# A change to a kernel

A Trainium2 kernel in raw Bass. Each change is traced through the code before it is run; then its result is given, and at the end why.

## The inputs

From the reference program:

~~~python
D_MODEL = 1024
BATCH = 1
SEQ = 256
DEPTH = 1
GRID_W = 64
CTX_LEN = 256
MIX_W = D_MODEL
F_GROUPS = 4
F_DIM = D_MODEL // 8
FOURIER_W = F_GROUPS * F_DIM
GDN_HEADS = 4
GDN_DK = D_MODEL // 8
GDN_DV = D_MODEL // 8
QK_W = GDN_HEADS * GDN_DK
V_W = GDN_HEADS * GDN_DV
IN_W = FOURIER_W + 2 * QK_W + 2 * V_W + 4 * GDN_HEADS
SHORT_CONV = 3
CHUNK = 64
D_FF = ((8 * D_MODEL // 3 + 127) // 128) * 128
EPS = 1e-6
DEPTH_2 = 2
Q_BLOCK = 128
ROPE_BASE = 10000.0
RET_HEADS = 4
RET_DK = 128
RET_DV = 256
RET_QK = RET_HEADS * RET_DK
RET_V = RET_HEADS * RET_DV
LRU_WIDTH = D_MODEL
LRU_BLOCKS = 8
LRU_BW = LRU_WIDTH // LRU_BLOCKS
CONV_W = 4
LRU_C = 8.0
FOX_HEADS = 8
FOX_DH = 128
FOX_W = FOX_HEADS * FOX_DH
D_FF_2 = 4 * D_MODEL
N_BRANCH = 3
SPLITS = (RET_QK, RET_QK, RET_V, RET_V, LRU_WIDTH, LRU_WIDTH, FOX_W, FOX_W, FOX_W, FOX_HEADS, N_BRANCH * D_MODEL)
D_IN = 2 * RET_QK + 2 * RET_V + 2 * LRU_WIDTH + 3 * FOX_W + FOX_HEADS + N_BRANCH * D_MODEL
def setup_inputs(seed=0):
    out = dict(first_inputs(seed))
    for name, value in second_inputs(seed + 1).items():
        if name != "x":
            out[name + "_2"] = value
    return out
def setup_inputs(seed=0):
    import zlib
    import numpy as np
    out = dict(_drawn_inputs(seed))
    spreads = {}
    factors = {'c_ctx': 3.913, 'conv_b_2': 3.066, 'lru_b_a_2': 38.095, 'lru_b_x_2': 8.0, 'ctx': 2.678}
    for name, (base, spread) in spreads.items():
        noise = np.random.default_rng([zlib.crc32(name.encode()), seed]).standard_normal(out[name].shape)
        drawn = base * np.exp(spread * noise) if base else spread * noise
        out[name] = jnp.asarray(drawn.astype(out[name].dtype))
    for name, factor in factors.items():
        out[name] = (out[name] * factor).astype(out[name].dtype)
    return out
~~~

## The kernel

This version passes the check below. Parts that the changes do not touch are left out, as marked.

~~~python
import math
from contextlib import ExitStack
import numpy as np
import concourse.bass as bass
from concourse import mybir
P = 128
D = 1024
KT = D // P
T = 256
TT = T // P
EPS = 1e-6
CH = 2048
# ... lines 13 to 15 left out
GRID_W = 64
ROWS = T // GRID_W
HEADS = 4
MLP_B = 4096 // P
LRU_C = 8.0
N_Q, N_KV, N_UZ = 0, 2, 6
N_OUT1, N_UP, N_DOWN = 10, 14, 36
N_LAYER = 47
(L_FQK, L_FV, L_RQK, L_RV, L_LX, L_RG, L_FOXO, L_LY, L_LRU, L_G2, L_RETO, L_G0, L_LRUO, L_G1, L_WOUT, L_MLP) = (
    0, 8, 12, 16, 20, 24, 28, 32, 36, 37, 41, 45, 49, 53, 57, 61)
# ... lines 26 to 28 left out
LAYER_CH = 93
# ... lines 30 to 48 left out
C_ID, C_TRIU, C_ONES, C_OMEAN = 0, 128, 256, 384
N_COMMON = 512
A_TRIL, A_STR, A_LVL, A_CC, A_SC, A_CL, A_SL = 0, 128, 384, 384 + 14 * 128, 384 + 15 * 128, 384 + 16 * 128, 384 + 16 * 128 + 512
# ... lines 52 to 54 left out
N_CU = max(N_CA, N_CB)
# ... lines 56 to 64 left out
def build_program(nc, io, layers=LAYERS):
    f32, f32r = mybir.dt.float32, mybir.dt.float32r
    ALU, ACT, AX = mybir.AluOpType, mybir.ActivationFunctionType, mybir.AxisListType.X
# ... lines 68 to 71 left out
    with ctx:
# ... lines 73 to 90 left out
        F = [room(8192) for _ in range(4)]
# ... lines 92 to 98 left out
        cu = new("consts_stage", [P, N_CU])
# ... lines 100 to 114 left out
        sm = new("smalls", [P, 12, 32])
        room((64 - place[0]) % 256)
        A = [room(8192) for _ in range(7)]
        assert (A[0] - F[0]) % 256 == 0
        print_left = 229344 - place[0]
        ident, triu, ones, omean = (cc[:, o:o + P] for o in (C_ID, C_TRIU, C_ONES, C_OMEAN))
        ps = ctx.enter_context(nc.psum_tensor("ps", [P, 8, 512], f32))
        sems = {}
        def S(name):
            if name not in sems:
                sems[name] = ctx.enter_context(nc.semaphore(name))
            return sems[name]
# ... lines 127 to 129 left out
        class Order:
            def __init__(self, eng, name):
                self.eng, self.sem, self.n = eng, S(name), 0
            def mark(self, ins):
                ins.then_inc(self.sem, 1)
                self.n = self.n + 1
# ... lines 136 to 138 left out
        def bc(ap, n):
            ap = ap.unsqueeze(len(ap.shape))
            return ap.to_broadcast(list(ap.shape[:-1]) + [n])
        def bmid(ap, n):
            ap = ap.unsqueeze(1)
            return ap.to_broadcast([ap.shape[0], n, ap.shape[2]])
        def flat(ap):
            s = ap.shape
            return ap if len(s) == 2 else ap.rearrange("p a b -> p (a b)") if len(s) == 3 else ap.rearrange("p a b c -> p (a b c)")
# ... lines 148 to 153 left out
        uz = at("uz", [P, 8, T], A[3])
        y_kv = at("y_kv", [P, 8, 2, T], A[4])
        y_q = at("y_q", [P, 4, T], A[6])
        th_kv = at("th_kv", [P, 8, 2, T], A[0])
        th_q = at("th_q", [P, 4, T], A[0] + 16384)
        k_tok = at("k_tok", [P, 4, 4, P], F[0])
        v_tok = at("v_tok", [P, 4, 4, P], F[1])
        q_tok = at("q_tok", [P, 2, 4, P], F[2])
        sq_kq = at("sq_kq", [P, 16, P], A[0])
        sq_q = at("sq_q", [P, 8, P], A[1])
        kT = at("kT", [P, 4, 4, P], A[1])
        qT = at("qT", [P, 2, 4, P], F[2] + 4096)
        attnT = at("attnT", [P, 2, 2, 4, P], A[2])
        U = at("U", [P, 2, 4, 4, P], A[4])
        Bm = at("Bm", [P, 4, 4, P], A[0])
# ... lines 169 to 171 left out
        X = at("X", [P, 4, 4, 64], F[3])
        dec = at("dec", [P, 2, 4, P], F[3])
        dem = at("dem", [P, 2, 4, P], F[3] + 4096)
        St = at("state", [P, 2, 4, P], A[0])
        o_tok = at("o_tok", [P, 2, 4, P], A[0] + 4096)
# ... lines 177 to 203 left out
        s01 = at("s01", [P, 2 * KT, T], A[0])
# ... lines 205 to 214 left out
        fox_s = at("fox_s", [P, 8, 384], A[4])
# ... lines 216 to 222 stand in the diff
            return o if o <= L_LRU else o - 1
        LAYER_J = 80
# ... lines 225 to 260 left out
        def _(pe):
            mm, tr = nc.tensor.matmul, nc.tensor.transpose
# ... lines 263 to 274 left out
            def feat_chunk(wp, bank, s, ready=None):
# ... lines 276 to 321 left out
            def job(fn, n0, j0, count, s, strict=False):
                def four(i, m):
                    for c in range(m):
                        begin(i + (n0 + c), i + (j0 + c), strict and isinstance(i, int) and i + c == 0)
                        fn((n0 + c) % 2, (j0 + c) % 2, s).then_inc(S("chunk_done"), 1)
                if count >= 8:
                    if strict:
                        four(0, 4)
                        with pe.Fori(1, count // 4) as i:
                            four(i * 4, 4)
                    else:
                        with pe.Fori(0, count // 4) as i:
                            four(i * 4, 4)
                    if count % 4:
                        four(count // 4 * 4, count % 4)
                else:
                    four(0, count)
# ... lines 339 to 351 left out
                    last.then_inc(S("norm_ms"), 1)
# ... lines 353 to 359 stand in the diff
                first, n, bank = [x for x in ADA_BATCH if x[0] <= i < x[0] + x[1]][0]
                j = i - first
                for c in range(2):
                    pe.wait_ge(S(f"ada_loaded{c}"), 16 * (i + 1))
                    for k in range(KT):
                        strip = k % 4 * 32
                        last = mm(ps[strip:strip + 32, bank, c * T:(c + 1) * T], cs_wide[:, k, 32 - 3 * j:64 - 3 * j],
                                  ada_raw[:, c, k * T:(k + 1) * T], start=j == 0 and c == 0 and k < 4,
                                  stop=j == n - 1 and k >= 4, skip_group_check=True)
                    last.then_inc(S("ada_used"), 1)
            def ada_tr(b):
                first, n, bank = ADA_BATCH[b]
                r = 0 if 2 * first + ADA_FIRST < 24 else 2
                pe.wait_ge(S("ada_rows"), b + 1)
                for c in range(4):
                    last = mm(ps[:, bank, c * 8:c * 8 + n], rows[:, c * P:(c + 1) * P], sel[:, r:r + 3 * n - 2:3], start=True, stop=True)
                last.then_inc(S("ada_cols"), 1)
# ... lines 377 to 407 left out
            for c in range(4):
# ... lines 409 to 421 left out
                feat_chunk(n % 2, bank, 0).then_inc(S("chunk_done"), 1)
# ... lines 423 to 455 stand in the diff
            for t in range(4):
                mm(ps[:, 7, t * 8:t * 8 + 4], triu, g_[:, t, 0:4], start=True, stop=True)
                mm(ps[:, 7, t * 8 + 4:t * 8 + 8], tril, g_[:, t, 4:8], start=True, stop=True)
                last = mm(ps[:, 7, 32 + t * 8:32 + t * 8 + 8], ones, g_[:, t, :], start=True, stop=True)
# ... lines 460 to 468 stand in the diff
                    bank = MAT_BANK[e % 2]
                    if e > 1:
                        pe.wait_ge(S("mat_ev"), e - 1)
                    for h in range(HEADS):
                        mm(ps[:, bank, h * P:(h + 1) * P], kT[:, t, h, :], kT[:, t, h, :], start=True, stop=True)
                    if t >= 2:
                        for h in range(HEADS):
                            mm(ps[:, bank + 1, h * P:(h + 1) * P], kT[:, t, h, :], qT[:, t - 2, h, :], start=True, stop=True)
                    for h in range(HEADS):
                        col = d * 4 + h
# ... lines 479 to 486 stand in the diff
                    pcol, rcol = (0, 1) if d == 0 else (1, 0)
                    def half(ap, which):
                        return ap.rearrange("p (g two s) -> p g two s", two=2, s=size)[:, :, which, :]
                    if lvl == 6:
# ... lines 491 to 504 left out
                    for g in range(4):
                        if lvl > 0:
                            pe.wait_ge(S("inv_u"), d * 28 + (lvl - 1) * 4 + g + 1)
                        for h in range(HEADS):
                            for r in (0, 64):
# ... lines 510 to 519 stand in the diff
                        for h in range(HEADS):
# ... lines 521 to 524 left out
                    for g in range(4):
                        pe.wait_ge(S("inv_t"), d * 20 + (lvl - 1) * 4 + g + 1)
                        for h in range(HEADS):
                            for r in (0, 64):
                                last = mm(ps[r:r + 64, 4 + g, h * 64:(h + 1) * 64], Tm[r:r + 64, g, h, :],
# ... lines 530 to 535 stand in the diff
                    e = st * 2 + d
                    t = (st if d == 0 else [1, 0, 3, 2][st])
                    if st > 0:
                        pe.wait_ge(S("scan_s"), e - 1)
                    for h in range(HEADS):
                        last = mm(ps[:, 4 + d, h * P:(h + 1) * P], kT[:, t, h, :], St[:, d, h, :], start=True, stop=True)
                    if t >= 2:
                        if st == 3:
                            pe.wait_ge(S("scan_o"), 2 * (d + 1))
# ... lines 545 to 551 stand in the diff
                    pe.wait_ge(S("scan_r"), e + 1)
# ... lines 553 to 559 stand in the diff
                    pe.wait_ge(S("scan_v"), e + 1)
                    for h in range(HEADS):
                        last = mm(ps[:, 4 + d, h * P:(h + 1) * P], k_tok[:, t, h, :], v2[:, d, h, :], start=True, stop=True)
                    if st >= 2:
                        pe.wait_ge(S("scan_o"), (st - 2) * 4 + d * 1 + 1)
# ... lines 565 to 573 stand in the diff
            for g in range(4):
# ... lines 575 to 598 left out
            pe.wait_ge(S("evicted"), J_OUT1)
            for c in range(4):
                begin(N_OUT1 + c, None)
                feat_chunk((N_OUT1 + c) % 2, c, 1).then_inc(S("chunk_done"), 1)
# ... lines 603 to 612 stand in the diff
                    pe.wait_ge(S("lo_ready"), i + (N_UP + c + 1))
                    pe.wait_ge(S("evicted"), J_UP if first else i + (J_UP + c - 3))
# ... lines 615 to 621 left out
            down = [(i // FB, i % FB, N_DOWN + i // 16, i % 16) for i in range(KT * FB)]
# ... lines 623 to 630 stand in the diff
                    pe.wait_ge(S("evicted"), J_UP + 19)
                if o == 2 and k == 0:
                    pe.wait_ge(S("evicted"), J_DOWN)
# ... lines 634 to 639 left out
                elif o % 2 == 1 and k == FB - 1:
                    last.then_inc(S("down_done"), 1)
# ... lines 642 to 653 stand in the diff
                        more = {"ready": ready} if c == 0 and ready is not None else {}
                        fn((n0 + off + c) % 2, (j0 + JL(off) + c) % 2, src, **more).then_inc(S("chunk_done"), 1)
                        if c < len(after) and after[c]:
                            after[c]()
                nlf = sm[:, 1, 0:16].rearrange("p (t h) -> p t h", t=2)
                def ff_rows():
                    pe.wait_ge(S("sw_wide"), 2 + L)
                    pe.wait_ge(S("ff_h"), L + 1)
# ... lines 662 to 665 left out
                def cum():
# ... lines 667 to 669 left out
                    mm(ps[:, 7, 24:32], triu, nlf[:, 1, :], start=False, stop=True).then_inc(S("cum_mm"), 1)
# ... lines 671 to 726 left out
                def ret_tr():
# ... lines 728 to 730 left out
                    for b in range(8):
                        for t in range(2):
                            last = tr(ps[:, 4 + b // 2, b % 2 * T + t * P:b % 2 * T + t * P + P],
                                      o_[:, t, b // 2, b % 2 * P:b % 2 * P + P], ident)
# ... lines 735 to 741 stand in the diff
                group(tok_chunk, L_RV, 1, [None, lambda: fox_tr(0), lambda: fox_tr(4), fox_out])
                group(feat_chunk, L_LX, 1, [rope])
                group(feat_chunk, L_RG, 1, [ret_scores, None, None, ret_out])
                group(feat_chunk, L_FOXO, 0, ready=ar + 2)
# ... lines 746 to 750 left out
                for b in (4, 5, 6, 7, 0, 1, 2, 3, 8, 9, 10, 11, 12, 13, 14, 15):
                    if b == 2:
                        pe.wait_ge(S("evicted"), j0 + JL(L_LRU))
# ... lines 754 to 764 left out
                for c in range(4):
# ... lines 766 to 769 left out
                    else:
# ... lines 771 to 779 stand in the diff
                    if hf == 0:
                        begin(n, j)
                        mod_chunk(n % 2, j % 2, 1, 4 + 2 * L).then_inc(S("chunk_done"), 1)
                        job(feat_chunk, n + 1, j + 1, 3, 1)
# ... lines 784 to 788 left out
                    for c in range(8):
                        begin(n + 8 + c, None)
                        deep_chunk((n + 8 + c) % 2, c, hf, ready=all_ready if c == 0 else None).then_inc(S("chunk_done"), 1)
# ... lines 792 to 798 stand in the diff
            def prep(n, s4, s2, o=0):
# ... lines 800 to 809 left out
                act_(w_hi[:, s2, o:CH], raw[:, s4, o:CH], ACT.Copy).then_inc(S("hi_ready"), 1)
            def prep_halves(n):
                act.wait_ge(S(f"raw_loaded{n % RAW}"), n // RAW * 16 + 16)
                act.wait_ge(S("chunk_done"), n - 1)
                act_(w_hi[:, n % 2, 0:CH // 2], raw[:, n % RAW, 0:CH // 2], ACT.Copy).then_inc(S("half_hi"), 1)
# ... lines 815 to 818 left out
            def job(n0, j0, count, dst, func=ACT.Copy, scale=1.0, sl=slice(0, 512), hook=None):
                def four(i, m):
                    for c in range(m):
                        n = n0 + c + 2
                        if isinstance(i, int):
                            prep(i + n, (i + n) % RAW, (i + n) % 2)
                        else:
                            prep((i + n, i * (16 // RAW) + (n // RAW * 16 + 16)), n % RAW, n % 2)
                        if hook:
                            hook(i, c)
                        else:
                            evict(dst(i + c), (j0 + c) % 2, i + (n0 + c), func, scale, ps[:, (j0 + c) % 2, sl])
                looped = loop_part(n0, count)
                if looped:
                    with act.Fori(0, looped // 4) as i:
                        four(i * 4, 4)
                for r in range(looped, count, 4):
                    four(r, min(4, count - r))
# ... lines 837 to 863 left out
            def ada_rows(b):
                first, n, bank = ADA_BATCH[b]
                act.wait_ge(S("ada_used"), 2 * (first + n))
                if b >= 1:
                    act.wait_ge(S("ada_cols"), b)
                act_(rows[:, :], ps[:, bank, :], ACT.Copy).then_inc(S("ada_rows"), 1)
            def ada_out(b):
                first, n, bank = ADA_BATCH[b]
                m = ADA_FIRST + 2 * first
                act.wait_ge(S("ada_cols"), b + 1)
                act_(mod_raw[:, m // 24, m % 24 * 2:m % 24 * 2 + 4 * n].rearrange("p (j c) -> p j c", c=4),
                     ps[:, bank, 0:32].rearrange("p (c j) -> p j c", c=4)[:, 0:n, :], ACT.Copy).then_inc(S("ada_out"), 1)
# ... lines 876 to 889 left out
            for c in range(2):
# ... lines 891 to 895 left out
                act_(pre_q[:, 2 * c:2 * c + 2, 1:T + 1], ps[:, n % 2, :].rearrange("p (b t) -> p b t", b=2), ACT.Copy)\
                    .then_inc(S("evicted"), 1)
                if c == 0:
                    mod_hi(1, xc, None, act_hi[0])
            for c in range(4):
                n = N_KV + c
                prep(n + 2, (n + 2) % RAW, n % 2)
                if c == 0:
                    act.wait_ge(S("ab_rows_mm"), 1)
                    act_(ab_rows[:, :], ps[:, 7, :], ACT.Copy).then_inc(S("ab_rows"), 1)
                if c == 2:
                    act.wait_ge(S("ab_abs"), 1)
                    act_(sm[:, 2, :], sm[:, 2, :], ACT.Tanh, scale=0.5)
                    act_(sm[:, 3, :], sm[:, 3, :], ACT.Exp, scale=-1.0)
                    act_(sm[:, 4, 0:8], V("a_log", 8), ACT.Exp).then_inc(S("ab_act"), 1)
                act.wait_ge(S("chunk_done"), n + 1)
# ... lines 912 to 946 stand in the diff
                        if i < 16:
                            act_(flat(Uc[:, i % 4, :, :]), ps[:, 4 + i % 4, 0:T], ACT.Copy).then_inc(S("inv_u"), 1)
                        else:
# ... lines 950 to 956 stand in the diff
            act_(th_z[:, :, :], uz[:, 4:8, :], ACT.Tanh, scale=0.5).then_inc(S("z_tanh"), 1)
            act_(o_sq[:, :, :], o_tok[:, :, :, :].rearrange("p t h n -> p (t h) n"), ACT.Square).then_inc(S("o_sq"), 1)
            act.wait_ge(S("o_ss"), 1)
            act_(sm[:, 5, 0:8], sm[:, 5, 0:8], ACT.Sqrt, scale=1.0 / P, bias=eps[:, :]).then_inc(S("o_std"), 1)
            act.wait_ge(S("four_mm"), 1)
            act_(m1[:, :, :, :].rearrange("p (a g) m n -> p a (g m n)", a=2), ps[:, 4:6, :], ACT.Copy).then_inc(S("four_ev"), 1)
# ... lines 963 to 967 left out
            act_(yfd[:, 0:4, :].rearrange("p (a b) t -> p a (b t)", a=2), ps[:, 4:6, :], ACT.Copy).then_inc(S("split_src"), 1)
# ... lines 969 to 1003 left out
            def up_mid(i, c):
                act.wait_ge(S("evicted"), i + (J_UP + c - 1))
                act_(mid_hi1[:, bass.ds(i + (c - 2), 1), :], gm[:, c % 2:c % 2 + 1, :], ACT.Copy).then_inc(S("mid_hi"), 1)
# ... lines 1007 to 1018 left out
            for c in range(11):
# ... lines 1020 to 1030 stand in the diff
                while outs < 4 and (2 * outs * FB + 2 * FB - 1) // 16 == c:
                    done = ("down_done", outs + 1) if outs < 3 else ("chunk_done", n + 1)
# ... lines 1033 to 1036 left out
            for L in range(layers):
                n0, j0 = N_LAYER + L * LAYER_CH, J_LAYER + L * LAYER_J
                ns, sp_ = 5 + 4 * L, 4 * L
                if L == 0:
                    act.dma_start(cu[:, 0:N_CB], io["consts_b"]).then_inc(S("consts_b"), 16)
                norm_x(ns, x, a6, 5 + 8 * L)
                mod_hi(3 + 2 * L, a5, mod[:, 0:8], act_hi[1])
                def group(off, dst, after=(), n0=n0, j0=j0):
                    for c in range(4):
                        n = n0 + off + c
                        prep(n + 2, (n + 2) % RAW, n % 2)
                        evict(dst(c), (j0 + JL(off) + c) % 2, n)
                        if c < len(after) and after[c]:
                            after[c]()
                def to(t):
                    return lambda c: flat(t[:, 2 * c:2 * c + 2, :])
                def hi_of(e, src, hi):
                    return lambda: split(e, src, hi)
                def ff_h(hf):
                    for b in range(4 * hf, 4 * hf + 4):
                        ins = act_(a6[:, b, :], a5[:, b, :], ACT.Identity, bias=mod[:, b:b + 1])
                    if hf == 1:
                        ins.then_inc(S("ff_h"), 1)
                def lam_exp():
# ... lines 1061 to 1115 left out
                def lru_gates(bs):
                    for b in bs:
                        dst = s7 if b < 8 else s8
                        act_(dst[:, b % 8, :], ps[:, b // 2, b % 2 * T:b % 2 * T + T], ACT.Tanh, scale=0.5,
                             bias=gs[:, 3, b:b + 1] if b < 8 else sm[:, 4, b - 8:b - 7]).then_inc(S("lru_ev"), 1)
                def wout_hi(c):
                    act.wait_ge(S("gated"), 12 * L + 9 + c)
                    act_(act_hi[0][:, 2 * c:2 * c + 2, :], s0[:, 2 * c:2 * c + 2, :], ACT.Copy, scale=0.5).then_inc(S("wout_hi"), 1)
# ... lines 1124 to 1135 left out
                    act_(s6[:, :, :], s6[:, :, :], ACT.Sqrt).then_inc(S("lru_sqrt"), 1)
# ... lines 1137 to 1143 stand in the diff
                act.wait_ge(S("mods_done"), 4 + L)
                group(L_RV, lambda c: vtok_r[:, :, c * T:(c + 1) * T], [None, lambda: fox_tr(0), lambda: fox_tr(4), fox_out])
                group(L_LX, to(s8), [fox_split])
# ... lines 1147 to 1207 left out
        def _(dve):
            order = Order(dve, "dve_order")
            tt, ts, stt = nc.vector.tensor_tensor, nc.vector.tensor_scalar, nc.vector.scalar_tensor_tensor
            red = nc.vector.tensor_reduce
# ... lines 1212 to 1223 left out
            def job(n0, count, hook=None):
                def four(i, m):
                    for c in range(m):
                        n = n0 + c + 2
                        prep(i + n, n % RAW, n % 2)
                        if hook:
                            hook(i, c)
                looped = loop_part(n0, count)
                if looped:
                    with dve.Fori(0, looped // 4) as i:
                        four(i * 4, 4)
                for r in range(looped, count, 4):
                    four(r, min(4, count - r))
# ... lines 1237 to 1270 left out
            def residual(k, i, bank, tmp, g):
# ... lines 1272 to 1277 left out
                for q in range(4):
# ... lines 1279 to 1281 left out
                    for b in (2 * q, 2 * q + 1):
                        ins = stt(x[:, b, :], tmp[:, b, :], g[:, b:b + 1], x[:, b, :], ALU.mult, ALU.add)
# ... lines 1284 to 1342 left out
            def conv_kv(c):
                dve.wait_ge(S("evicted"), c + 3)
                for i in range(3):
                    for b in (2 * c, 2 * c + 1):
                        w = V("conv", 1, i * 12 + 4 + b)
                        y, src = y_kv[:, b, :, :], pre_kv[:, b, :, i:T + i]
                        ins = ts(y, src, w, None, ALU.mult) if i == 0 else stt(y, src, w, y, ALU.mult, ALU.add)
# ... lines 1350 to 1364 left out
            def decay_part():
# ... lines 1366 to 1369 left out
                tt(s32(1), s32(0), bmid(tneg, 4), ALU.mult).then_inc(S("g_ready"), 1)
            for c in range(4):
# ... lines 1372 to 1377 left out
                    ab_part()
# ... lines 1379 to 1410 stand in the diff
            dve.wait_ge(S("gc_mm"), 1)
# ... lines 1412 to 1416 left out
            ts(sm[:, 7, :], sm[:, 8, :], -1.0, None, ALU.mult).then_inc(S("gc_ev"), 1)
            dve.wait_ge(S("gc_ev"), 1)
            tril = cu[:, A_TRIL:A_TRIL + P]
            def mat_decay(d, t):
                e, cols = d * 4 + t, slice(t * 8 + d * 4, t * 8 + d * 4 + 4)
                dve.wait_ge(S("mat_mm"), e + 1)
                b6 = ps[:, MAT_BANK[e % 2] + 2, :].rearrange("p (h n) -> p h n", h=4)
                order(tt(dec[:, e % 2, :, :], b6, bc(sm[:, 6, cols], P), ALU.subtract))
                ts(dec[:, e % 2, :, :], dec[:, e % 2, :, :], 0.0, None, ALU.min).then_inc(S("dec_min"), 1)
# ... lines 1426 to 1442 stand in the diff
                    if t < 3:
# ... lines 1444 to 1446 left out
                for lvl in range(7):
# ... lines 1448 to 1452 left out
                    if lvl == 0:
                        dve.wait_ge(S("mat_ev"), 4 * (d + 1))
# ... lines 1455 to 1459 left out
                        for g in range(4):
                            dve.wait_ge(S("inv_x_mm"), d * 28 + g + 1)
                            order(tt(Tm[:, g, :, :], ps[:, 4 + g, 0:T].rearrange("p (h n) -> p h n", h=4), bmid(level(d), 4), ALU.mult))
                            order.mark(tt(Tm[:, g, :, :], bmid(identc, 4), Tm[:, g, :, :], ALU.subtract))
                            tt(Uc[:, g, :, :], bmid(identc, 4), Uc[:, g, :, :], ALU.subtract).then_inc(S("inv_u"), 1)
                        continue
                    if lvl == 6:
# ... lines 1467 to 1472 stand in the diff
                               -1.0, None, ALU.mult).then_inc(S("inv_u"), 1)
                        continue
                    for g in range(4):
                        if lvl == 1:
                            dve.wait_ge(S("inv_u"), d * 28 + g + 1)
                            dve.wait_ge(S("dve_order"), order.n)
                        dve.wait_ge(S("inv_x_mm"), d * 28 + lvl * 4 + g + 1)
                        tt(X[:, g, :, :], ps[:, 4 + g, 0:T].rearrange("p (h n) -> p h n", h=4), bmid(level(d), 4), ALU.mult)\
                            .then_inc(S("inv_x"), 1)
                    for g in range(4):
                        dve.wait_ge(S("inv_t_mm"), d * 20 + (lvl - 1) * 4 + g + 1)
                        Tg = half(Tm[:, g, :, :], pcol)
# ... lines 1485 to 1493 stand in the diff
                cols = lambda d: slice(tile(d) * 8 + d * 4, tile(d) * 8 + d * 4 + 4)
                b4 = lambda i: ps[:, i, :].rearrange("p (h n) -> p h n", h=4)
                for d in range(2):
                    dve.wait_ge(S("scan_p_mm"), st * 2 + d + 1)
                    order(tt(Rm[:, d, :, :], b4(4 + d), bc(sm[:, 7, cols(d)], P), ALU.mult))
                    tt(Rm[:, d, :, :], Rm[:, d, :, :], v_tok[:, tile(d), :, :], ALU.add).then_inc(S("scan_r"), 1)
# ... lines 1500 to 1506 left out
                for d in range(2):
                    dve.wait_ge(S("scan_w_mm"), st * 2 + d + 1)
# ... lines 1509 to 1564 left out
            def up_steps(i, c):
# ... lines 1566 to 1573 left out
                for at_, tap in enumerate((0, 1, 2, 3, 5, 6, 7, 8)):
                    src = gpad[:, s, tap // 3:tap // 3 + ROWS, tap % 3:tap % 3 + GRID_W]
# ... lines 1576 to 1578 left out
                    ins = stt(acc, src, w, acc, ALU.mult, ALU.add)
# ... lines 1580 to 1584 left out
                    if at_ in pieces:
# ... lines 1586 to 1588 left out
                        ins = tt(w_lo[:, w_slot, o], raw[:, r_slot, o], w_hi[:, w_slot, o].bitcast(f32), ALU.subtract)
# ... lines 1590 to 1611 left out
            def layer_vectors(L):
                v = lambda name, n=1, i=0: V(name, n, i, L)
                order(ts(sm[:, 6, 8:16], v("lam", 8), -1.0, None, ALU.mult))
                order(ts(sm[:, 6, 0:8], sm[:, 6, 8:16], 0.0, None, ALU.max))
                tt(sm[:, 3, 0:8], sm[:, 6, 8:16], v("lam", 8), ALU.max).then_inc(S("lam_abs"), 1)
                order(ts(gs[:, 3, :], v("b_a", 8), 0.5, None, ALU.mult))
# ... lines 1618 to 1624 stand in the diff
            job(N_DOWN, 9)
# ... lines 1626 to 1628 left out
            for L in range(layers):
                n0 = N_LAYER + L * LAYER_CH
                j0 = J_LAYER + L * LAYER_J
# ... lines 1632 to 1638 left out
                def lam():
                    dve.wait_ge(S("lam_exp"), L + 1)
# ... lines 1641 to 1643 left out
                def group(off, after=(), n0=n0):
                    for c in range(4):
                        n = n0 + off + c
                        prep(n + 2, (n + 2) % RAW, n % 2)
                        for f in (after[c] if c < len(after) else ()):
                            f()
# ... lines 1650 to 1698 left out
                def opened(t, u, signal=True):
                    def f():
# ... lines 1701 to 1703 left out
                        ins = stt(flat(t[:, o, :]), gate_t[u % 2], 1.0, flat(t[:, o, :]), ALU.add, ALU.mult)
# ... lines 1705 to 1729 left out
                def conv(tap, bs=range(8)):
                    def f():
# ... lines 1732 to 1735 left out
                        for b in bs:
                            w = v("conv_w", 1, tap * 8 + b)
                            if tap == 3:
                                ins = ts(s5[:, b, :], s8[:, b, :], w, v("conv_b", 1, b), ALU.mult, ALU.add)
# ... lines 1740 to 1850 left out
    triu = (i[:, None] <= i[None, :]).astype(np.float64)
# ... lines 1852 to 1860 left out
    for lvl in range(7):
        size = 1 << lvl
        group, second = i // (2 * size), i % (2 * size) >= size
# ... lines 1864 to 1877 left out
    inv = np.float32(10000.0) ** (-np.arange(half, dtype=np.float32) / np.float32(half))
# ... lines 1879 to 1908 left out
    for L in range(LAYERS):
# ... lines 1910 to 1933 left out
    for L in range(LAYERS):
# ... lines 1935 to 1946 left out
    for L in range(LAYERS):
# ... lines 1948 to 1965 left out
~~~

## The check

Each version is built for the chip and then run in the instruction-level simulator with its race detector on. The run must end, and the outputs must be finite and agree with the reference within bounds. A version can fail by a data race, a semaphore race, a deadlock, NaN or inf, wrong values, a read of memory that it has not written, or a refusal by the build. The simulator fills memory that was never written with NaN and refuses most reads of bytes that still belong to an earlier tile. The race detector takes semaphore waits and drains, with what follows from them, as order. Queue order serves between TensorE's matmuls and transposes, except in the row-tile case below; on another engine it does not order a compute instruction's write after an earlier compute instruction's read, whatever the distance. It also counts as data races, when nothing orders them, two engines on one PSUM bank and 32-partition quadrant, reads included; two matmuls from different row tiles of one tiling mode into one bank and quadrant; and two Pool instructions in which different Q7 cores both read or both write the same 16 partitions, the cores being counted from each operand's start partition. A wait on an engine's compute instruction covers its earlier compute instructions. Most reads of SBUF or PSUM bytes last written under another tensor's name are refused, padding included.

## Change 1, to the kernel above

~~~diff
--- before.py
+++ after.py
@@ -216,7 +216,8 @@
         fox_pt = at("fox_pt", [P, 8, 384], A[0])
         MAT_BANK = (4, 1)
         KV_BANK = (2, 0, 2, 5)
-        ADA_BATCH = ((0, 8, 4), (8, 5, 2), (13, 7, 0), (20, 6, 1), (26, 3, 2), (29, 3, 6))
+        KQ_BANK = (3, 5, 6, 7, 1, 2)
+        ADA_BATCH = ((0, 8, 4), (8, 8, 0), (16, 4, 0), (20, 8, 1), (28, 4, 6))
         J_OUT1, J_UP, J_DOWN = 10, 14, 36
         J_LAYER = 40
         def JL(o):
@@ -353,7 +354,7 @@
             def norm(k, sq):
                 for q in range(4):
                     norm_part(k, sq, q)
-            def keep_warm(n, bank=6):
+            def keep_warm(n, bank):
                 for _ in range(n):
                     mm(ps[:, bank, :], ident, cc[:, :], start=True, stop=True)
             def ada_mm(i):
@@ -423,33 +424,35 @@
                 ada_mm(2 + c)
             for c in range(4):
                 job(feat_chunk, N_UZ + c, N_UZ + c, 1, 1)
-                if c == 2:
-                    ada_tr(0)
-                ada_mm(6 + c)
-            ada_mm(10)
+                if c % 2 == 1:
+                    ada_mm(6 + c // 2)
+            pe.wait_ge(S("y_ready"), 1)
+            for g in range(6):
+                if g == 4:
+                    pe.wait_ge(S("evicted"), 10)
+                for h in range(HEADS):
+                    src = y_kv[:, h, g // 2, g % 2 * P:g % 2 * P + P] if g < 4 else y_q[:, h, (g - 4) * P:(g - 3) * P]
+                    last = tr(ps[:, KQ_BANK[g], h * P:(h + 1) * P], src, ident)
+                last.then_inc(S("kq_tr"), 1)
+            ada_tr(0)
             pe.wait_ge(S("ada_out"), 1)
-            pe.wait_ge(S("y_ready"), 1)
-            groups = [("k", t) for t in range(4)] + [("v", t) for t in range(4)] + [("q", t) for t in range(2)]
-            for g, (kind, t) in enumerate(groups):
-                if g >= 3:
-                    pe.wait_ge(S("tr_ev"), g - 2)
+            for t in range(4):
+                if t > 0:
+                    pe.wait_ge(S("v_ev"), t)
                 for h in range(HEADS):
-                    src = y_q[:, h, t * P:(t + 1) * P] if kind == "q" else \
-                        y_kv[:, h + (4 if kind == "v" else 0), t // 2, t % 2 * P:t % 2 * P + P]
-                    last = tr(ps[:, 4 + g % 3, h * P:(h + 1) * P], src, ident)
-                last.then_inc(S("tr_mm"), 1)
-            ada_mm(11)
-            ada_mm(12)
-            pe.wait_ge(S("kq_norm"), 1)
-            pe.wait_ge(S("tr_ev"), 10)
+                    last = tr(ps[:, 4, h * P:(h + 1) * P], y_kv[:, 4 + h, t // 2, t % 2 * P:t % 2 * P + P], ident)
+                last.then_inc(S("v_tr"), 1)
+                if t == 1:
+                    ada_mm(8)
             for g in range(6):
+                pe.wait_ge(S("kq_norm"), g + 1)
                 if g >= 3:
                     pe.wait_ge(S("trb_ev"), g - 2)
                 for h in range(HEADS):
                     src = k_tok[:, g, h, :] if g < 4 else q_tok[:, g - 4, h, :]
-                    last = tr(ps[:, 4 + g % 3, h * P:(h + 1) * P], src, ident)
+                    last = tr(ps[:, KQ_BANK[g % 3], h * P:(h + 1) * P], src, ident)
                 last.then_inc(S("trb_mm"), 1)
-            ada_tr(1)
+            ada_mm(9)
             pe.wait_ge(S("g_ready"), 1)
             g_ = sm[:, 1, :].rearrange("p (t c) -> p t c", t=4)
             tril = cu[:, A_TRIL:A_TRIL + P]
@@ -460,9 +463,7 @@
             last.then_inc(S("gc_mm"), 1)
             pe.wait_ge(S("trb_ev"), 6)
             pe.wait_ge(S("gc_ev"), 1)
-            pe.wait_ge(S("ada_out"), 2)
-            inv = 0
-            seen_ev = 0
+            pe.wait_ge(S("v_ev"), 4)
             for d in range(2):
                 for t in range(4):
                     e = d * 4 + t
@@ -479,8 +480,13 @@
                         last = mm(ps[:, bank + 2, h * P:(h + 1) * P], g_[:, t, col:col + 1].to_broadcast([P, P]),
                                   triu if d == 0 else tril, start=True, stop=True)
                     last.then_inc(S("mat_mm"), 1)
-                    if t >= 1:
-                        ada_mm(12 + 4 * d + t)
+                    if e in (1, 3, 5):
+                        ada_mm({1: 10, 3: 11, 5: 15}[e])
+                    if e == 6:
+                        ada_tr(1)
+                    if e == 7:
+                        pe.wait_ge(S("ada_out"), 2)
+                        ada_mm(16)
                 pe.wait_ge(S("mat_ev"), 4 * (d + 1))
                 for lvl in range(7):
                     size = 1 << lvl
@@ -510,10 +516,9 @@
                                 last = mm(ps[r:r + 64, 4 + g, h * 64:(h + 1) * 64], Bm[r:r + 64, g, h, r:r + 64],
                                           ident[r:r + 64, r:r + 64] if lvl == 0 else Tm[r:r + 64, g, h, :], start=True, stop=True)
                         last.then_inc(S("inv_x_mm"), 1)
+                    if lvl % 2 == 1:
+                        ada_mm((12, 17)[d] + lvl // 2)
                     if lvl == 0:
-                        if d == 1:
-                            ada_tr(2)
-                        ada_mm(16 + 4 * d)
                         continue
                     for g in range(4):
                         pe.wait_ge(S("inv_x"), d * 24 + (lvl - 1) * 4 + g + 1)
@@ -530,6 +535,7 @@
                                           ident[r:r + 64, r:r + 64], start=True, stop=True)
                         last.then_inc(S("inv_tr"), 1)
                 pe.wait_ge(S("inv_u"), d * 28 + 28)
+            ada_tr(2)
             pe.wait_ge(S("scan_init"), 1)
             for st in range(4):
                 for d in range(2):
@@ -545,7 +551,7 @@
                         for h in range(HEADS):
                             last = mm(ps[:, 6 + d, h * P:(h + 1) * P], qT[:, t - 2, h, :], St[:, d, h, :], start=True, stop=True)
                     last.then_inc(S("scan_p_mm"), 1)
-                ada_mm(21 + 2 * st)
+                ada_mm(20 + 2 * st)
                 for d in range(2):
                     e = st * 2 + d
                     t = (st if d == 0 else [1, 0, 3, 2][st])
@@ -553,7 +559,7 @@
                     for h in range(HEADS):
                         last = mm(ps[:, 4 + d, h * P:(h + 1) * P], U[:, d, t, h, :], Rm[:, d, h, :], start=True, stop=True)
                     last.then_inc(S("scan_w_mm"), 1)
-                ada_mm(22 + 2 * st)
+                ada_mm(21 + 2 * st)
                 for d in range(2):
                     e = st * 2 + d
                     t = (st if d == 0 else [1, 0, 3, 2][st])
@@ -565,9 +571,7 @@
                         for h in range(HEADS):
                             last = mm(ps[:, 6 + d, h * P:(h + 1) * P], attnT[:, d, t - 2, h, :], vn[:, d, h, :], start=True, stop=True)
                     last.then_inc(S("scan_s_mm"), 1)
-                if st == 2:
-                    ada_tr(3)
-            ada_tr(4)
+            ada_tr(3)
             pe.wait_ge(S("scan_s"), 8)
             CC, SC = cu[:, A_CC:A_CC + P], cu[:, A_SC:A_SC + P]
             pe.wait_ge(S("scan_o"), 8)
@@ -603,10 +607,10 @@
                 if c > 0:
                     norm_part(2, norm_sq1, c - 1)
             norm_part(2, norm_sq1, 3)
-            ada_mm(29)
-            ada_mm(30)
+            ada_mm(28)
+            keep_warm(3, 4)
             norm(3, norm_sq1)
-            ada_mm(31)
+            keep_warm(3, 4)
             def up(i, m):
                 for c in range(m):
                     first = isinstance(i, int) and i == 0
@@ -623,8 +627,8 @@
             down = down[0:16] + down[FB:32] + down[16:FB] + down[32:]
             for at_, (o, k, n, b) in enumerate(down):
                 first_of_chunk, last_of_chunk = at_ % 16 == 0, at_ % 16 == 15
-                if at_ == 48:
-                    ada_tr(5)
+                if at_ == 16:
+                    ada_mm(29)
                 if first_of_chunk:
                     pe.wait_ge(S("lo_ready"), n + 1)
                 if at_ == 0:
@@ -642,12 +646,17 @@
                 if o % 2 == 0 and o >= 2 and k == FB - 1:
                     norm_part(4, sq_down, o // 2 - 1)
             norm_part(4, sq_down, 3)
-            keep_warm(4)
+            ada_mm(30)
+            keep_warm(2, 0)
             for L in range(layers):
                 n0, j0 = N_LAYER + L * LAYER_CH, J_LAYER + L * LAYER_J
                 ns, ar = 5 + 4 * L, 2 + 8 * L
                 norm(ns, a6)
-                keep_warm(4)
+                if L == 0:
+                    ada_mm(31)
+                    keep_warm(2, 0)
+                else:
+                    keep_warm(4, 6)
                 def group(fn, off, src, after=(), ready=None, n0=n0, j0=j0):
                     for c in range(4):
                         begin(n0 + off + c, j0 + JL(off) + c)
@@ -735,7 +744,10 @@
                     last.then_inc(S("ret_tr"), 1)
                 begin(n0 + L_FQK, j0 + L_FQK)
                 mod_chunk((n0 + L_FQK) % 2, (j0 + L_FQK) % 2, 1, 3 + 2 * L).then_inc(S("chunk_done"), 1)
-                job(feat_chunk, n0 + L_FQK + 1, j0 + L_FQK + 1, 3, 1)
+                for c in range(1, 4):
+                    job(feat_chunk, n0 + L_FQK + c, j0 + L_FQK + c, 1, 1)
+                    if L == 0 and c == 1:
+                        ada_tr(4)
                 group(feat_chunk, L_FQK + 4, 1, [ff_rows, ff])
                 group(tok_chunk, L_FV, 1, [None, cum, lambda: fox_scores(0), lambda: fox_scores(4)])
                 group(feat_chunk, L_RQK, 1)
@@ -771,9 +783,9 @@
                         feat_chunk(n % 2, c, 0).then_inc(S("chunk_done"), 1)
                         norm_part(ns + 1, a6, c - 1)
                 norm_part(ns + 1, a6, 3)
-                keep_warm(4)
+                keep_warm(4, 6)
                 norm(ns + 2, a6)
-                keep_warm(4)
+                keep_warm(4, 6)
                 for hf in range(2):
                     n = n0 + L_MLP + 16 * hf
                     j = j0 + JL(L_MLP) + 8 * hf
@@ -792,7 +804,7 @@
                         if hf == 1 and c % 2 == 0 and c >= 2:
                             norm_part(ns + 3, a6, c // 2 - 1)
                 norm_part(ns + 3, a6, 3)
-                keep_warm(4)
+                keep_warm(4, 6)
         @block.scalar
         def _(act):
             act_ = nc.scalar.activation
@@ -912,35 +924,35 @@
                 bank = KV_BANK[c]
                 act_(pre_kv[:, 2 * c:2 * c + 2, :, 1:T + 1],
                      ps[:, bank:bank + 2, :].rearrange("p s (b t) -> p b s t", b=2), ACT.Copy).then_inc(S("evicted"), 1)
+            job(N_UZ, N_UZ, 1, lambda i: flat(uz[:, 2 * i:2 * i + 2, :]))
             act.wait_ge(S("conv"), 1)
             act_(th_kv[:, :, :, :], y_kv[:, :, :, :], ACT.Tanh, scale=0.5)
             act_(th_q[:, :, :], y_q[:, :, :], ACT.Tanh, scale=0.5).then_inc(S("conv_tanh"), 1)
-            job(N_UZ, N_UZ, 1, lambda i: flat(uz[:, 2 * i:2 * i + 2, :]))
             for c in range(1, 4):
                 job(N_UZ + c, N_UZ + c, 1, lambda i: flat(uz[:, 2 * (i + c):2 * (i + c) + 2, :]))
-                if c == 2:
-                    ada_rows(0)
-                if c == 3:
-                    ada_out(0)
-            act.wait_ge(S("tr_ev"), 10)
-            act_(sq_kq[:, :, :], k_tok[:, :, :, :].rearrange("p t h n -> p (t h) n"), ACT.Square)
-            act_(sq_q[:, :, :], q_tok[:, :, :, :].rearrange("p t h n -> p (t h) n"), ACT.Square).then_inc(S("kq_sq"), 1)
-            ada_rows(1)
+            ada_rows(0)
+            for g in range(6):
+                act.wait_ge(S("kq_tr"), g + 1)
+                dst = sq_kq[:, 4 * g:4 * g + 4, :] if g < 4 else sq_q[:, 4 * g - 16:4 * g - 12, :]
+                act_(flat(dst), ps[:, KQ_BANK[g], :], ACT.Square).then_inc(S("kq_sq"), 1)
+            ada_out(0)
             act.wait_ge(S("kq_ss"), 1)
             act_(sm[:, 5, 0:24], sm[:, 5, 0:24], ACT.Sqrt, scale=0.25, bias=eps[:, :]).then_inc(S("kq_std"), 1)
+            for t in range(4):
+                act.wait_ge(S("v_tr"), t + 1)
+                act_(flat(v_tok[:, t, :, :]), ps[:, 4, :], ACT.Copy, scale=0.5).then_inc(S("v_ev"), 1)
             for g in range(6):
                 act.wait_ge(S("trb_mm"), g + 1)
                 dst = kT[:, g, :, :] if g < 4 else qT[:, g - 4, :, :]
-                act_(flat(dst), ps[:, 4 + g % 3, :], ACT.Copy).then_inc(S("trb_ev"), 1)
-            ada_out(1)
+                act_(flat(dst), ps[:, KQ_BANK[g % 3], :], ACT.Copy).then_inc(S("trb_ev"), 1)
             act.wait_ge(S("gc_diff"), 1)
             act_(sm[:, 8:11, :], sm[:, 8:11, :], ACT.Exp).then_inc(S("gc_exp"), 1)
             for e in range(8):
                 act.wait_ge(S("dec_min"), e + 1)
                 act_(dec[:, e % 2, :, :], dec[:, e % 2, :, :], ACT.Exp).then_inc(S("dec_exp"), 1)
-                if e == 7:
-                    ada_rows(2)
-                    ada_out(2)
+                if e == 6:
+                    ada_rows(1)
+                    ada_out(1)
                 if e % 4 == 3:
                     for i in range(20):
                         act.wait_ge(S("inv_tr"), e // 4 * 20 + i + 1)
@@ -950,7 +962,7 @@
                             act_(U[0:64, e // 4, i % 4, :, 0:64], ps[0:64, 4 + i % 4, 0:T].rearrange("p (h n) -> p h n", h=4), ACT.Copy)
                             act_(U[64:P, e // 4, i % 4, :, 64:P], ps[64:P, 4 + i % 4, 0:T].rearrange("p (h n) -> p h n", h=4), ACT.Copy)\
                                 .then_inc(S("inv_u"), 1)
-            for b in (3, 4):
+            for b in (2, 3):
                 ada_rows(b)
                 ada_out(b)
             act.wait_ge(S("scan_o"), 8)
@@ -1020,11 +1032,7 @@
                 n = N_DOWN + c
                 if c < 9:
                     prep(n + 2, (n + 2) % RAW, n % 2)
-                if c == 1:
-                    ada_rows(5)
-                if c == 3:
-                    ada_out(5)
-                elif c == 9:
+                if c == 9:
                     sqrt_table()
                 elif c == 10:
                     prep(N_LAYER, N_LAYER % RAW, N_LAYER % 2)
@@ -1137,7 +1145,8 @@
                 def gelu():
                     act.wait_ge(S("gelu_in"), L + 1)
                     act_(s1[:, :, :], s1[:, :, :], ACT.Tanh, scale=math.sqrt(2.0 / math.pi)).then_inc(S("gelu_tanh"), 1)
-                group(L_FQK, to(s01), [None, lambda: ff_h(0), lambda: ff_h(1), lam_exp])
+                group(L_FQK, to(s01), [lambda: ada_rows(4) if L == 0 else None, lambda: ff_h(0),
+                                       lambda: [ff_h(1), ada_out(4) if L == 0 else None], lam_exp])
                 group(L_FQK + 4, lambda c: flat(s01[:, 8 + 2 * c:10 + 2 * c, :]), [ff_copy, None, ff_exp])
                 group(L_FV, lambda c: vtok_f[:, :, c * T:(c + 1) * T])
                 group(L_RQK, to(s6), [None, lambda: fox_exp(0), lambda: fox_exp(4)])
@@ -1379,32 +1388,27 @@
                 if c == 2:
                     decay_part()
             conv_kv(3)
+            job(N_UZ, 1)
             dve.wait_ge(S("conv_tanh"), 1)
             order(stt(flat(y_q[:, :, :]), flat(th_q[:, :, :]), 1.0, flat(y_q[:, :, :]), ALU.add, ALU.mult))
             stt(flat(y_kv[:, :, :, :]), flat(th_kv[:, :, :, :]), 1.0, flat(y_kv[:, :, :, :]), ALU.add, ALU.mult).then_inc(S("y_ready"), 1)
-            job(N_UZ, 1)
             job(N_UZ + 1, 3)
-            for g in range(10):
-                dve.wait_ge(S("tr_mm"), g + 1)
-                src = ps[:, 4 + g % 3, :]
-                if g < 4:
-                    ins = nc.vector.tensor_copy(flat(k_tok[:, g, :, :]), src)
-                elif g < 8:
-                    ins = ts(flat(v_tok[:, g - 4, :, :]), src, 0.5, None, ALU.mult)
+            for g in range(6):
+                dve.wait_ge(S("kq_sq"), g + 1)
+                src = sq_kq[:, 4 * g:4 * g + 4, :] if g < 4 else sq_q[:, 4 * g - 16:4 * g - 12, :]
+                ins = red(sm[:, 5, 4 * g:4 * g + 4], src, AX, ALU.add)
+                if g < 5:
+                    order.mark(ins)
                 else:
-                    ins = nc.vector.tensor_copy(flat(q_tok[:, g - 8, :, :]), src)
-                ins.then_inc(S("tr_ev"), 1)
-            dve.wait_ge(S("kq_sq"), 1)
-            order(red(sm[:, 5, 0:16], sq_kq[:, :, :], AX, ALU.add))
-            red(sm[:, 5, 16:24], sq_q[:, :, :], AX, ALU.add).then_inc(S("kq_ss"), 1)
+                    ins.then_inc(S("kq_ss"), 1)
             dve.wait_ge(S("kq_std"), 1)
             order(nc.vector.reciprocal(sm[:, 5, 0:24], sm[:, 5, 0:24]))
             order(ts(sm[:, 5, 0:16], sm[:, 5, 0:16], 0.5, None, ALU.mult))
             order(ts(sm[:, 5, 16:24], sm[:, 5, 16:24], 0.5 * P ** -0.5, None, ALU.mult))
-            k3 = k_tok[:, :, :, :].rearrange("p t h n -> p (t h) n")
-            q3 = q_tok[:, :, :, :].rearrange("p t h n -> p (t h) n")
-            order(tt(k3, k3, bc(sm[:, 5, 0:16], P), ALU.mult))
-            tt(q3, q3, bc(sm[:, 5, 16:24], P), ALU.mult).then_inc(S("kq_norm"), 1)
+            for g in range(6):
+                dst = k_tok[:, g, :, :] if g < 4 else q_tok[:, g - 4, :, :]
+                tt(dst, ps[:, KQ_BANK[g], :].rearrange("p (h n) -> p h n", h=4), bc(sm[:, 5, 4 * g:4 * g + 4], P), ALU.mult)\
+                    .then_inc(S("kq_norm"), 1)
             lvl_masks = cu[:, A_LVL:A_LVL + 14 * P].rearrange("p (l n) -> p l n", l=14)
             order(tt(lvl_masks[:, :, 0:64], lvl_masks[:, :, 0:64], lvl_masks[:, :, 64:P], ALU.add))
             order(tt(identc, ident[:, 0:64], ident[:, 64:P], ALU.add))
@@ -1426,17 +1430,16 @@
             def mat_tile(d, t):
                 e, cols = d * 4 + t, slice(t * 8 + d * 4, t * 8 + d * 4 + 4)
                 b4, b5 = (ps[:, MAT_BANK[e % 2] + i, :].rearrange("p (h n) -> p h n", h=4) for i in range(2))
-                dm, bt = dem[:, e % 2, :, :], Bm[:, t, :, :]
+                bt = Bm[:, t, :, :]
                 dve.wait_ge(S("dec_exp"), e + 1)
-                order(tt(dm, dec[:, e % 2, :, :], bmid(triu if d == 0 else tril, 4), ALU.mult))
-                order.mark(tt(bt, b4, dm, ALU.mult))
+                order.mark(tt(bt, b4, dec[:, e % 2, :, :], ALU.mult))
                 done = order.n
                 if t >= 2:
-                    order.mark(tt(attnT[:, d, t - 2, :, :], b5, dm, ALU.mult))
+                    at_ = attnT[:, d, t - 2, :, :]
+                    order(tt(at_, b5, dec[:, e % 2, :, :], ALU.mult))
+                    order.mark(tt(at_, at_, bmid(triu if d == 0 else tril, 4), ALU.mult))
                 dve.wait_ge(S("dve_order"), done)
-                order(tt(bt, bt, bc(sm[:, 2, cols], P), ALU.mult))
-                strict = cu[:, A_STR + d * P:A_STR + (d + 1) * P]
-                tt(bt, bt, bmid(strict, 4), ALU.mult).then_inc(S("mat_ev"), 1)
+                tt(bt, bt, bc(sm[:, 2, cols], P), ALU.mult).then_inc(S("mat_ev"), 1)
             for d in range(2):
                 mat_decay(d, 0)
                 for t in range(4):
@@ -1467,6 +1470,9 @@
                         for g in range(4):
                             dve.wait_ge(S("inv_x_mm"), d * 28 + 24 + g + 1)
                             nc.vector.tensor_copy(flat(X[hi:hi + 64, g, :, :]), ps[hi:hi + 64, 4 + g, 0:T]).then_inc(S("inv_x"), 1)
+                        if d == 1:
+                            order(nc.vector.memset(St[:, :, :, :], 0.0))
+                            nc.vector.memset(o_tok[:, :, :, :], 0.0).then_inc(S("scan_init"), 1)
                         for g in range(4):
                             dve.wait_ge(S("inv_u_mm"), d * 4 + g + 1)
                             ts(U[lo:lo + 64, d, g, :, hi:hi + 64], ps[lo:lo + 64, 4 + g, T:2 * T].rearrange("p (h n) -> p h n", h=4),
@@ -1485,9 +1491,8 @@
                         tt(Tg, Tg, ps[:, 4 + g, 0:P].rearrange("p (h g s) -> p h g s", h=4, s=size), ALU.subtract)\
                             .then_inc(S("inv_t"), 1)
                 dve.wait_ge(S("inv_u"), d * 28 + 28)
-            order(nc.vector.memset(St[:, :, :, :], 0.0))
-            nc.vector.memset(o_tok[:, :, :, :], 0.0).then_inc(S("scan_init"), 1)
             dve.wait_ge(S("scan_init"), 1)
+            dve.wait_ge(S("v_ev"), 4)
             oc = 0
             for st in range(4):
                 tile = lambda d: (st if d == 0 else [1, 0, 3, 2][st])
@@ -1618,7 +1623,7 @@
                 order(ts(sm[:, 4, 0:8], v("b_x", 8), 0.5, None, ALU.mult))
                 nc.vector.tensor_copy(sw_wide[:, :, 0:8], sw[:, SW_FF + L * 64:SW_FF + (L + 1) * 64].rearrange("p (k c) -> p k c", k=KT))\
                     .then_inc(S("sw_wide"), 1)
-                dve.wait_ge(S("ada_out"), 3 + 3 * L)
+                dve.wait_ge(S("ada_out"), 3 + 2 * L)
                 tt(mod[:, :], mod_raw[:, 1 + L, :], v("b_ada", 48), ALU.add).then_inc(S("mods_done"), 1)
                 dve.wait_ge(S("mods_done"), 4 + L)
                 order(stt(gs[:, 0, :], mod[:, 8:16], 1.0, v("g_pre_mix", KT), ALU.add, ALU.mult))
~~~

### Trace

1. Hunks in order.
- `ADA_BATCH` becomes five batches on banks 4, 0, 0, 1, 6; `KQ_BANK = (3, 5, 6, 7, 1, 2)` is new.
- `keep_warm` loses its default bank.
- PE: k/q transposes to six banks (`kq_tr`), v through bank 4 (`v_tr`/`v_ev`), `trb` on banks 3, 5, 6; `tr_mm`/`tr_ev` go.
- PE: `ada_mm`/`ada_tr` move through tiles, levels, scan, up/down and layer 0.
- ACT: uz job 6 precedes the `conv` wait; squares come from PSUM; v is evicted by ACT; `ada_rows`/`ada_out` move.
- DVE: reductions per group, `k_tok`/`q_tok` written normalised from PSUM, masks dropped from `Bm`, `scan_init` memsets earlier, `ada_out` wait 3+2L.

2. Does every ada unit run once, in order? 0 to 5 before uz; 6, 7 at c=1, 3; 8 at t=1; 9 after `trb`; 10, 11 at e=1, 3; 12, 13, 14 at d=0 levels 1, 3, 5; 15 at e=5; 16 at e=7; 17 to 19 at d=1; 20+2st and 21+2st give 20 to 27; then 28, 29, 30, 31. All 32 in order, so `ada_loaded` at 16*(i+1) matches. `j` reaches 7, so `cs_wide[:, k, 11:43]`, as an eight-unit batch had before. The batches split at 8 and 20 as the old ones did, so no batch crosses a `mod_raw` row. The third `ada_out` completes unit 19, the fifth unit 31: 3+2L fits.

3. K/q banks. Could `tr` overwrite a bank still being read? Banks 3, 5, 6, 2 held kv chunks. `y_ready` follows `conv_tanh`, on ACT after the kv evictions. Bank 1 held uz; `pe.wait_ge(S("evicted"), 10)` counts 2 q + 4 kv + 4 uz. Bank 7's `ab_rows` copy is earlier on ACT. ACT squares bank g after `kq_tr` g+1. DVE reads those banks only after `kq_std`, which ACT issues after all squares. `trb` g=0 writes bank 3 after `kq_norm` 1, g=1 bank 5 after 2, g=2 bank 6 after 3; g=3 adds `trb_ev` 1. The gc matmuls write bank 7 after `kq_norm` 6. Closed.

4. Bank 4. `ada_tr(0)` waits for `ada_rows` 1 and follows ACT's read; v t=0 waits for `ada_out` 1, t>0 for `v_ev` t. ACT runs rows(0), six squares, out(0), sqrt, v, `trb`; PE runs `kq_tr`, tr(0), v, `trb`. DVE needs only `kq_sq` and `kq_std`. No cycle. Tile e=0 takes banks 4, 5, 6 after `trb_ev` 6 and `v_ev` 4.

5. Aliases. `sq_kq` and `sq_q` cover `th_kv`, last read by the DVE op that gives `y_ready`; ACT writes them after `kq_tr`, which is behind that wait. `kT` covers `sq_q` in A[1]; its write follows `trb_mm`, `kq_norm`, `kq_ss`, so the reductions are done. `U` covers `y_kv`, still read by v transposes: does DVE no longer wait for them? `dve.wait_ge(S("gc_mm"), 1)` is a later PE instruction and covers them. `v_tok` has writer ACT; DVE now has `v_ev` 4 before the scan reads it.

6. New operands. `act_(flat(dst), ps[:, KQ_BANK[g], :], ACT.Square)` is 512 fp32 into [P, 4, 128]. The normalising `tt` has one PSUM input and one broadcast SBUF input, legal by the Trainium skill's PSUM page, which allows VectorE one tensor input there. `red` fills `4*g:4*g+4`, ending at 24. The 0.25 and 0.5 factors are unchanged.

7. Startup reorder. ACT prep(8) needs chunk 6 done; PE chunk 6 needs prep(6), already made in the kv loop. DVE prep(8) needs ACT's hi part, now also before the `conv` wait, so DVE does not wait on a `conv_tanh` that waits on it: `conv_kv(3)` precedes `job(N_UZ, 1)`. uz goes to A[3] earlier; the placement of `pre_kv` and `pre_q` is left out.

8. Masks. Is `Bm` without strictness wrong? Decay is clipped by `min 0`, so unwanted entries stay finite. Level 0 multiplies by `level(d)`. At levels 1 to 5, X is B times a block-diagonal T, then masked by whole blocks; block (I, J) depends only on B_IJ, so the mask afterwards equals a mask before. Level 6 uses opposite 64-halves; its matmul lines are left out, but the needed off-diagonal half is wholly strict. `attnT` still gets triu/tril in a second multiply. Values hold.

9. DVE write after read on `dec`. `mat_decay` for e+2 rewrites `dec[:, e % 2]`. The `bt` read is marked and waited through `done`; the `attnT` read is inside `order(...)`. Both are closed by waits, not queue order. The final `attnT` multiply precedes the `mat_ev` instruction, so PE's wait covers it.

10. Early memset. `St` and `o_tok` cover `Bm` in A[0]. The DVE loop has waited `inv_x_mm` to 28+24+4 = 56, all X products of d=1. The following `inv_u_mm` product consumes X; its operand lines are left out, but it waits on the X copy and forms U from it. DVE's own earlier `Bm` reads are covered by `inv_u` waits at level 1. Both memsets are ordered before the scan.

11. Batch 1 on bank 0 is open from unit 8 to 15; tiles use 1 to 6, the inverse 4 to 7. PE issues `mat_mm` 7 before `ada_tr(1)`, so ACT reaches e=6, runs rows(1) at `ada_used` 32, then out(1) at `ada_cols` 2. PE's `ada_out` 2 at e=7 clears, and unit 16 restarts bank 0. Batch 2 has rows(2) at 40, after all inverse copies; `ada_tr(2)` sits after the inverse. Batch 3 on bank 1 begins after all tiles; rows(3) at 56 needs unit 27, inside the last scan step. The printed scan waits of PE lean on DVE, not on ACT.

12. Batch 4 on bank 6 stays open from unit 28 to layer 0. The warm-ups in that span now name 4 or 0, so none clears it. `keep_warm(2, 0)` comes after `norm_part(4, sq_down, 3)`. In layer 0 ACT runs rows(4) after chunk 0's eviction, at `ada_used` 64, satisfied by unit 31 before the group; PE runs `ada_tr(4)` after chunk 1, ACT `ada_out(4)` after chunk 2. No cycle. The second half of down, `ff_rows` and the norms have their bank lines left out; a bank 6 use there would collide. Layer 1's vectors overwrite `gs` and `mod`, so they belong late in layer 0, after the fifth `ada_out`.

13. Ada loads. Their issuing lines are left out. Units 29 to 31 now run later relative to weight chunks; if one queue held both in a fixed order, a load waiting on `ada_used` could hold back weights. Nothing printed shows that.

14. Correction to step 10: the memset's safety rests partly on level 6 not reading `Bm` after `inv_x_mm`; the names and the wait chain support this, though the lines are unseen.

15. Weighing: no printed line fails. The riskiest new access is the normalising read of six PSUM banks beside the `trb` writes, closed by `pe.wait_ge(S("kq_norm"), g + 1)`. The remaining risks are bank 6's longer life and the load order, both in unseen lines. The forecast is a pass, with a bank race or a hang as the next possibilities.

Verdict before the run: it passes the check (chance of passing: 70 in 100).

### Result

The version passed the check. It also gave the right result on a Trainium2 chip.

## Why change 1 passed

A near version failed with a data race:

~~~text
PsumBankConflict: PSUM bank conflict (core 0): DVE READ(ps) and the earlier PE WRITE(ps) both use PSUM bank 0, partitions 0-31, and nothing orders them: the earlier instruction is PE instruction #957 and engine DVE is only synchronized with PE instructions through #944.
Prior Instruction I-1787 :  PE Matmult out=[dt.float32@ps_set:[[4096, 32], [1, 256]]] in=[dt.float32@ada_raw_57_set+1024:[[4096, 128], [1, 256]], dt.float32@silu_c_wide_67_set+288:[[512, 128], [1, 32]]] start_tensor_calc=False stop_tensor_calc=False tile_size=(128, 32) tile_position=(0, 0) 
[cut]
~~~

From that version to this one:

~~~diff
--- before.py
+++ after.py
@@ -217,5 +217,5 @@
         MAT_BANK = (4, 1)
         KV_BANK = (2, 0, 2, 5)
-        KQ_BANK = (3, 5, 6, 7, 0, 1)
+        KQ_BANK = (3, 5, 6, 7, 1, 2)
         ADA_BATCH = ((0, 8, 4), (8, 8, 0), (16, 4, 0), (20, 8, 1), (28, 4, 6))
         J_OUT1, J_UP, J_DOWN = 10, 14, 36
~~~

The easiest place to break is `ada_mm(8)`, which PE issues inside the v loop at `t == 1`. It opens batch `(8, 8, 0)` on bank 0 while DVE may still be multiplying the k/q groups out of PSUM. Besides the `ada_loaded` waits, the printed waits PE has passed since the uz chunks are `y_ready`, `evicted` at 10, `ada_rows` at 1, `ada_out` at 1 and `v_ev` at 1. None requires `kq_norm`, whose first wait comes later, in the `trb` loop. ACT's v copies follow its Sqrt, not DVE's multiplies.

What keeps this right is `KQ_BANK = (3, 5, 6, 7, 1, 2)`, which leaves bank 0 out. Bank 1 is next written by tile e=1 and bank 2 by tile e=3, since a tile writes `bank + 1` only when `t >= 2`; both come after PE has waited for `kq_norm` 6.

The near version had `(3, 5, 6, 7, 0, 1)`, so group 4 sat in bank 0. Its message reports a DVE READ against PE instruction #957 in bank 0, partitions 0-31. The operand offsets +288 and +1024 fit k=4, c=0, j=0, which on bank 0 means unit 8 or unit 16. DVE was ordered only through #944. That fits the last matmul of `ada_tr(0)`, which DVE has behind it through `kq_std`: the eight v transposes of t=0 and t=1 are then #945 to #952, and the fifth matmul of unit 8 is #957. The repair changes only the banks of groups 4 and 5, and of these only group 4 was in bank 0, so the DVE read is group 4's multiply.

The deciding rule, two engines on one bank and quadrant unordered, is in the message; the Trainium skill's PSUM page also calls two engines there at the same time a hardware error.

The trace in hindsight. The forecast was right. One detail is false but harmless: step 4 gives tile e=0 bank 5, while a tile uses its middle bank only when `t >= 2`, so e=0 takes banks 4 and 6. Steps 3 and 15 carried it: the six banks are free when transposed into, and `pe.wait_ge(S("kq_norm"), g + 1)` guards the `trb` rewrites. The gap is unit 8. Step 11 compared bank 0 with the tiles and the inverse only, never with the k/q reads still pending, so the hazard the near version hit was not tested.

Steps 7, 8, 10, 12, 13 and 14 leaned on left-out lines: `pre_kv` placement, level 6 operands, bank 6 users, layer 1's vectors and the load queue. The pass settles these for the simulator and its race detector; the reported chip run gave the right result too.

To carry over. When PSUM tiles stay live longer because a later engine now reads them in place, list every matmul issued before that reader's semaphore is waited on, interleaved side work included, and check that its bank is not among them.
